# A change to a kernel

A Trainium2 kernel in Tile for eight cores. Each change is traced through the code before it is run; then its result is given, and at the end why.

## The inputs

From the reference program:

~~~python
D_MODEL = 2048
BATCH = 1
SEQ = 256
DEPTH = 2
CHUNK = 64
N_MIXERS = 2
N_HGRN_LAYERS = (DEPTH + 1) // 2
N_GMLP_LAYERS = DEPTH // 2
HGRN_EXPAND = 128
HGRN_HEADS = D_MODEL // HGRN_EXPAND
FORGET_DIM = HGRN_HEADS * HGRN_EXPAND
HGRN_HEAD_V = D_MODEL // HGRN_HEADS
HGRN_IN_WIDTH = 2 * FORGET_DIM + 2 * D_MODEL
GMLP_BLOCK = 128
GMLP_HALF = D_MODEL
GMLP_GROUPS = 16
GMLP_GROUP_DIM = GMLP_HALF // GMLP_GROUPS
D_FF = 4 * D_MODEL
NORM_EPS = 1e-6
kernel_name = "hgrn2_gmlp_interleaved_trunk"
_drawn_inputs = setup_float32
def setup_float32(seed: int = 0) -> dict:
    key = jax.random.key(0)
    ks = jax.random.split(key, 16)
    f32 = jnp.float32
    nrm = lambda k, shape, scale: jax.random.normal(k, shape, f32) * scale
    return {
        "x": nrm(ks[0], (BATCH, SEQ, D_MODEL), 1.0),
        "norm_mix": 1.0 + nrm(ks[1], (DEPTH, D_MODEL), 0.05),
        "norm_mlp": 1.0 + nrm(ks[2], (DEPTH, D_MODEL), 0.05),
        "final_norm": 1.0 + nrm(ks[3], (D_MODEL,), 0.05),
        "hgrn_w_in": nrm(ks[4], (N_HGRN_LAYERS, D_MODEL, HGRN_IN_WIDTH), D_MODEL ** -0.5),
        "hgrn_w_out": nrm(ks[5], (N_HGRN_LAYERS, D_MODEL, D_MODEL), D_MODEL ** -0.5),
        "hgrn_g_norm": 1.0 + nrm(ks[6], (N_HGRN_LAYERS, HGRN_HEAD_V), 0.05),
        "hgrn_lb_logits": nrm(ks[7], (DEPTH + 1, FORGET_DIM), 0.5),
        "gmlp_w_in": nrm(ks[8], (N_GMLP_LAYERS, D_MODEL, 2 * GMLP_HALF), D_MODEL ** -0.5),
        "gmlp_w_out": nrm(ks[9], (N_GMLP_LAYERS, GMLP_HALF, D_MODEL), GMLP_HALF ** -0.5),
        "gmlp_ln_gain": 1.0 + nrm(ks[10], (N_GMLP_LAYERS, GMLP_HALF), 0.05),
        "gmlp_ln_bias": nrm(ks[11], (N_GMLP_LAYERS, GMLP_HALF), 0.02),
        "gmlp_w_spatial": nrm(ks[12], (N_GMLP_LAYERS, GMLP_GROUPS, GMLP_BLOCK, GMLP_BLOCK), GMLP_BLOCK ** -0.5),
        "gmlp_b_spatial": 1.0 + nrm(ks[13], (N_GMLP_LAYERS, GMLP_GROUPS, GMLP_BLOCK), 0.1),
        "mlp_w1": nrm(ks[14], (DEPTH, D_MODEL, D_FF), D_MODEL ** -0.5),
        "mlp_w2": nrm(ks[15], (DEPTH, D_FF, D_MODEL), D_FF ** -0.5),
    }
def setup_float32(seed=0):
    import zlib
    import numpy as np
    out = dict(_drawn_inputs(seed))
    spreads = {}
    factors = {'gmlp_ln_gain': 3.694, 'gmlp_ln_bias': 8.0}
    for name, (base, spread) in spreads.items():
        noise = np.random.default_rng([zlib.crc32(name.encode()), seed]).standard_normal(out[name].shape)
        drawn = base * np.exp(spread * noise) if base else spread * noise
        out[name] = __import__('jax').numpy.asarray(drawn.astype(out[name].dtype))
    for name, factor in factors.items():
        out[name] = (out[name] * factor).astype(out[name].dtype)
    return out
def setup_inputs():
    return {k: jnp.asarray(v).astype(jnp.bfloat16) for k, v in setup_float32(0).items()}
~~~

## The kernel

This version passes the check below. Parts that the changes do not touch are left out, as marked.

~~~python
from concourse import mybir, masks
import concourse.bass as bass
import heapq
ACT = mybir.ActivationFunctionType
OP = mybir.AluOpType
F32 = mybir.dt.float32
BF16 = mybir.dt.bfloat16
I32 = mybir.dt.int32
AX = mybir.AxisListType
EPS = 1e-6
C8 = ("core_a", "core_b", "hbm")
def input_shard_spec():
# ... lines 13 to 25 left out
def kernel(tc, ins, outs):
# ... lines 27 to 29 left out
    V, S, P, T = nc.vector, nc.scalar, nc.gpsimd, nc.tensor
    DEP = mybir.DependencyInfo(mybir.DependencyClass.Sync, mybir.DependencyReason.DATA)
    wq = []
    st = {"sem": 0, "sm": 0, "pace": 4, "hold": False, "w": 0}
    pend = []
    def pump(n=1, gate=None):
        for _ in range(min(n, len(pend))):
            _, out_ap, in_ap, small = pend.pop(0)
            d = nc.sync.dma_start(out=out_ap, in_=in_ap)
            if small:
                continue
            if len(wq) >= st["pace"]:
                tc.add_manual_dep(d.ins, wq[-st["pace"]].ins.name, DEP, reason="pace")
            if gate is not None:
                tc.add_manual_dep(d.ins, gate.ins.name, DEP, reason="gate")
                gate = None
            wq.append(d)
    def need(key):
        while any(e[0] == key for e in pend):
            pump()
    def wdma(out_ap, in_ap, key=None, small=False):
        pend.append((key, out_ap, in_ap, small))
    mmul = T.matmul
    with (
        tc.sbuf_pool(name="wp", bufs=1) as wp,
        tc.sbuf_pool(name="act", bufs=1) as ap,
        tc.psum_pool(name="ps", bufs=1) as pp,
        tc.manual_schedule(),
    ):
        def mm():
            return pp.tile([128, 512], F32, name="mm", tag="mm", bufs=5)
        def sm():
            return pp.tile([128, 512], F32, name="sm", tag="sm", bufs=3)
        def smb():
            return pp.tile([128, 1024], BF16, name="smb", tag="sm", bufs=3)
        S.preload_act_table_set("natural_log_exp_and_others")
        rmx = ap.tile([18, 128], BF16, name="rmx")
# ... lines 67 to 74 stand in the diff
        R_MLP, R_LB, R_GN, R_LNG = 0, 4, 10, 11
        S.dma_start(out=rows[4:10, :], in_=ins["hgrn_lb_logits"][:, :].rearrange("l (m p) -> (l m) p", p=128))
        S.dma_start(out=rows[0:4, :], in_=ins["norm_mlp"][:, :].rearrange("l (m p) -> (l m) p", p=128))
        S.dma_start(out=rows[10:11, :], in_=ins["hgrn_g_norm"][:, :])
        S.dma_start(out=rows[11:13, :], in_=ins["gmlp_ln_gain"][:, :].rearrange("l (m p) -> (l m) p", p=128))
        w_in = wp.tile([128, 4, 16, 256], BF16, name="w_in", tag="W", bufs=3)
        def load_wo(src, name, ks=range(0, 16, 4), t=None):
            if t is None:
                t = wp.tile([128, 16, 256], BF16, name=name, tag="WO", bufs=2)
            for k in ks:
                wdma(t[:, k:k + 4, :], src[0, 128 * k:128 * (k + 4), :].rearrange("(k p) f -> p k f", p=128), name)
            return t
        def load_w1(l):
            t = wp.tile([128, 16, 1024], BF16, name=f"w1_{l}", tag="W", bufs=3)
            for c in range(0, 1024, 256):
                for k in range(0, 16, 4):
                    wdma(t[:, k:k + 4, c:c + 256],
                         ins["mlp_w1"][l, 128 * k:128 * (k + 4), c:c + 256].rearrange("(k p) f -> p k f", p=128), ("w1", l, c // 256))
            return t
        def load_w2(l):
            t = wp.tile([128, 8, 2048], BF16, name=f"w2_{l}", tag="W", bufs=3)
            for c in range(0, 2048, 256):
                for k in range(0, 8, 4):
                    wdma(t[:, k:k + 4, c:c + 256],
# ... lines 99 to 105 stand in the diff
                    wdma(xo[:, hf, :], ins["x"][0, 128 * hf:128 * hf + 128, bass.ds(pid * 256, 256)], small=True)
            for k in range(0, 16, 4):
                wdma(w_in[:, qi, k:k + 4, :],
                     ins["hgrn_w_in"][0, 128 * k:128 * (k + 4), bass.ds(pid * 256 + 2048 * qo, 256)].rearrange("(k p) f -> p k f", p=128))
        pump(99)
# ... lines 111 to 115 left out
        lnb = ap.tile([128, 256], BF16, name="lnb")
        wdma(lnb[:], ins["gmlp_ln_bias"][0:1, :].broadcast_to([128, 256]), small=True)
        grow = ap.tile([128, 256], BF16, name="grow")
# ... lines 119 to 125 stand in the diff
        onesb = ap.tile([128, 512], BF16, name="onesb")
        V.memset(onesb[:], 1.0)
        onesf = ap.tile([128, 128], F32, name="onesf")
        V.memset(onesf[:], 1.0)
        epst = ap.tile([128, 1], F32, name="epst")
        V.memset(epst[:], EPS)
# ... lines 132 to 135 left out
        identf = ap.tile([128, 128], F32, name="identf")
        V.tensor_copy(out=identf[:], in_=identb[:])
        def halves(t):
            return [t[:, 2048 * hf:2048 * hf + 2048].rearrange("p (r f) -> p r f", r=8) for hf in range(2)]
        xs_t = [ap.tile([128, 4096], BF16, name=f"xs{i}") for i in range(3)]
        xs = [halves(t) for t in xs_t]
        xT = xs_t[1][:].rearrange("p (k t) -> p k t", k=16)
        xsm = [ap.tile([128, 8, 2], F32, name=f"xsm{i}") for i in range(11)]
        shared = [t[:] for t in xs_t] + [t[:] for t in xsm]
        with tc.collective(replica_groups=[list(range(8))], shared_outs=shared, sems=40) as cc:
            def ag(dst, src, **how):
                s = cc.sems[st["sem"]]
                st["sem"] += 1
                inc = cc.remote_dma_broadcast_einops(dst, src, remote_sem=s, **(how or {"repeat": "R p f -> S p R f"}))
                cc.wait_inc(s, inc, acquire=[dst])
# ... lines 151 to 161 left out
            def bc_row(col, dst, eng=None):
                dg = ap.tile([128, 128], F32, name="dg", tag="dg", bufs=2)
                V.tensor_scalar(out=dg[:], in0=identf[:], scalar1=col, scalar2=None, op0=OP.mult)
                p_ = sm()
# ... lines 166 to 170 left out
            hp = hp_cm.__enter__()
            Et = [hp.tile([128, 2, 8, 128], BF16, name=f"Et{hf}") for hf in range(2)]
            for hf in range(2):
                V.memset(Et[hf][:], 0.0)
            def warm_up(n):
                warm = sm() if st["w"] else mm()
                for _ in range(n):
                    T.matmul(warm[:, 0:512], lhsT=onesb[:, 0:128], rhs=onesb[:], start=True, stop=True)
            warm_up(4)
            prx = smb()
            T.transpose(prx[:, 0:16], rmx[0:16, :], identb[0:16, 0:16])
            pmx = ap.tile([128, 16], F32, name="pmx")
            V.tensor_copy(out=pmx[:], in_=prx[:, 0:16])
            pmx1 = ap.tile([128, 2], F32, name="pmx1")
            def g_mix(l, m):
                return pmx1[:, m:m + 1]
# ... lines 187 to 216 stand in the diff
            lbe = ap.tile([128, 3, 2], F32, name="lbe")
            lbs = ap.tile([128, 2], F32, name="lbs")
# ... lines 219 to 237 stand in the diff
                V.tensor_tensor(out=lbm[:], in0=lbm[:], in1=lg[2], op=OP.max)
                for j in range(3):
                    P.tensor_tensor(out=lbe[:, j, :], in0=lg[j], in1=lbm[:], op=OP.subtract)
                S.activation(out=lbe[:], in_=lbe[:], func=ACT.Exp)
                P.tensor_tensor(out=lbs[:], in0=lbe[:, 0, :], in1=lbe[:, 1, :], op=OP.add)
                P.tensor_tensor(out=lbs[:], in0=lbs[:], in1=lbe[:, 2, :], op=OP.add)
# ... lines 244 to 249 stand in the diff
                px = smb()
                for m in range(2):
                    for hf in range(2):
                        T.transpose(px[:, 256 * m + 128 * hf:256 * m + 128 * hf + 128], xo[:, hf, 128 * m:128 * m + 128], identb[:])
                S.activation(out=h0[:].rearrange("p m t -> p (m t)"), in_=px[:, 0:512], func=ACT.Copy)
# ... lines 255 to 274 stand in the diff
            Lq = qc
            qt = ht("qt", BF16)
            gs, gc = [ht(n) for n in ("gs", "gc")]
            Lg = gc
            vt = hp.tile([128, 2, 256], BF16, name="vt")
            kd = hp.tile([128, 2, 128], BF16, name="kd")
# ... lines 281 to 286 stand in the diff
                (P if hf else V).tensor_tensor(out=bp[:, :, SL[hf]], in0=b[:, :, SL[hf]], in1=u[:, :, SL[hf]], op=OP.add)
            def decay(hf, i2):
                t0 = 128 * hf
                n = 32 * (i2 + 1)
                D = hp.tile([128, 2, 2, 128], F32, name="D", tag="D", bufs=2)
                r = b[:, :, t0 + 32 * i2 + 7:t0 + 32 * i2 + 24:16].unsqueeze(3).to_broadcast([128, 2, 2, n])
# ... lines 293 to 303 stand in the diff
                sl = SL[hf]
                (P if hf else V).tensor_tensor(out=A1[:, :, sl], in0=b[:, :, sl], in1=Lq[:, :, sl], op=OP.subtract)
            def q_arg2(hf):
                sl = SL[hf]
                V.tensor_tensor(out=A2[:, :, sl].rearrange("p h (i j) -> p h i j", j=16), in0=A1[:, :, sl].rearrange("p h (i j) -> p h i j", j=16),
                                in1=b[:, :, 128 * hf + 7:128 * hf + 128:16].unsqueeze(3).to_broadcast([128, 2, 8, 16]), op=OP.subtract)
            def q_exp(hf):
                S.activation(out=A2[:, :, SL[hf]], in_=A2[:, :, SL[hf]], func=ACT.Exp)
            def q_tilde(hf):
# ... lines 313 to 323 stand in the diff
                psc = sm()
                for h in range(2):
                    for i in range(8):
                        T.matmul(psc[:, 128 * h + 16 * i:128 * h + 16 * i + 16], lhsT=Et[hf][:, h, i, :],
                                 rhs=qt[:, h, 128 * hf + 16 * i:128 * hf + 16 * i + 16], start=True, stop=True)
                V.copy_predicated(out=sct[hf][:].rearrange("p h t -> p (h t)"), mask=cmask[:].rearrange("p h t -> p (h t)").bitcast(I32), data=psc[:, 0:256])
# ... lines 330 to 435 stand in the diff
            class Task:
                def __init__(self, gen, at):
                    self.gen, self.done, self.val = gen, False, None
# ... lines 439 to 449 left out
            def spend(us):
                clk["t"] += us
                run_due()
# ... lines 453 to 459 left out
            def kslice(t, kt):
                return t[:, kt // 2, 128 * (kt % 2):128 * (kt % 2) + 128]
            def sumsq(h, sl):
# ... lines 463 to 465 left out
                p_ = sm()
# ... lines 467 to 475 left out
            def rsqrt_col(ss):
                r = ms_eps(ss)
                q = ap.tile([128, 1], F32, name="rsq", tag="rsq", bufs=8)
                P.tensor_tensor(out=q[:], in0=r[:], in1=mhalf[:], op=OP.pow)
                return q
            def out_proj_pe(W, src):
                need("w_out" if W is w_out else "wgo")
                pw = [mm(), mm()]
                for m in range(2):
                    for kt in range(16):
                        mmul(pw[m][:, 0:128], lhsT=W[:, kt, 128 * m:128 * m + 128], rhs=kslice(src, kt), start=(kt == 0), stop=(kt == 15))
                    spend(1.05)
                return pw
            def out_proj_post(pw, hold, holdg, gain, hf, hnew, dst, after):
                sl = SL[hf]
# ... lines 491 to 498 stand in the diff
                yield 2.0
                t = yield from sumsq(hnew, sl)
                yield 6.0
# ... lines 502 to 505 left out
            def s2_row(r, hf):
                s2 = ap.tile([128, 128], F32, name="s2", tag="s2", bufs=2)
                dg = ap.tile([128, 128], F32, name="dg", tag="dg", bufs=2)
                V.tensor_scalar(out=dg[:], in0=identf[:], scalar1=r[:], scalar2=None, op0=OP.mult)
                for m in range(2):
                    P.tensor_scalar(out=h1g[:, m, SL[hf]], in0=h1[:, m, SL[hf]], scalar1=g_mix(1, m), scalar2=None, op0=OP.mult)
                yield 1.5
                p_ = sm()
                T.matmul(p_[:, 0:128], lhsT=onesf[:], rhs=dg[:], start=True, stop=True)
                S.activation(out=s2[:], in_=p_[:, 0:128], func=ACT.Copy)
                return s2
            def mlp_up(W, src):
                aT = ap2.tile([128, 8, 128], BF16, name="aT", tag="aT", bufs=2)
                def evac(f, n, p_):
# ... lines 520 to 537 stand in the diff
                for c in range(8):
                    need(("w2", 0, c))
                ptf = pt[:].rearrange("p s f -> p (s f)")
                groups = [((0,), (1,))] + [((2, 3),)] + [(tuple(range(c, c + 4)),) for c in (4, 8)] + [((12, 13),), ((14, 15),)]
                for gi in part:
                    banks = [(cts, mm()) for cts in groups[gi]]
                    n = 0
                    if len(banks) == 2:
                        for k in range(8):
                            for cts, p_ in banks:
                                mmul(p_[:, 0:128], lhsT=W[:, k, 128 * cts[0]:128 * cts[0] + 128], rhs=aT[:, k, :], start=(k == 0), stop=(k == 7))
                        spend(1.05)
                    else:
                        cts, p_ = banks[0]
                        for j, ct in enumerate(cts):
                            for k in range(8):
                                mmul(p_[:, 128 * j:128 * j + 128], lhsT=W[:, k, 128 * ct:128 * ct + 128], rhs=aT[:, k, :], start=(k == 0), stop=(k == 7))
                            if j % 2 == 1:
                                spend(1.05)
                    for bi, (cts, p_) in enumerate(banks):
                        w = 128 * len(cts)
                        o = ptf[:, 128 * cts[0]:128 * cts[0] + w]
                        if (gi + bi) % 2 == 0:
                            S.activation(out=o, in_=p_[:, 0:w], func=ACT.Copy)
                        else:
                            V.tensor_copy(out=o, in_=p_[:, 0:w])
            def new_ptk():
                return ap2.tile([128, 8, 128], BF16, name="ptk", tag="ptk", bufs=2)
            def fin_down(aT, pt, part, s0, n, eng):
                W = w2[1][:].rearrange("p k (s m f) -> p k s m f", s=8, m=2)
                for c in range(s0, s0 + n):
                    need(("w2", 1, c))
                p_ = mm()
# ... lines 571 to 580 left out
            def rs_sum(rs, s2, on_pe):
                sm_ = ap2.tile([128, 2, 128], F32, name="rsum", tag="rsum", bufs=1)
                s2b = s2[:].unsqueeze(1).to_broadcast([128, 2, 128])
                if on_pe:
                    p_ = sm()
# ... lines 586 to 592 left out
            h1 = ap.tile([128, 2, 256], F32, name="h1", tag="h", bufs=3)
            h1g = ap.tile([128, 2, 256], F32, name="h1g", tag="hgp3", bufs=1)
            tk1 = []
            for hf in range(2):
                pw = out_proj_pe(w_out, xs[0][hf])
                tk1.append(spawn(out_proj_post(pw, h0, h0g, lambda m: g_mlp(0, m), hf, h1, xs[2][hf], s2_row)))
# ... lines 599 to 603 left out
            for qi, qo in enumerate((1, 0)):
                for k in range(0, 16, 4):
                    wdma(wg[:, qi, k:k + 4, :],
                         ins["gmlp_w_in"][0, 128 * k:128 * (k + 4), bass.ds(pid * 256 + 2048 * qo, 256)].rearrange("(k p) f -> p k f", p=128), ("wg", qi))
# ... lines 608 to 615 stand in the diff
                sl = SL[hf]
                a2a(xs[1][hf], pt[:])
                yield 3.4
                s2 = join(tk1[hf])
                sm_ = rs_sum(xs[1][hf], s2, hf == 0)
                yield 1.5 if hf == 0 else 2.6
                hg = ap.tile([128, 256], BF16, name="hg", tag="hg", bufs=4)
                for m in range(2):
                    V.scalar_tensor_tensor(out=hg[:, 128 * m:128 * m + 128], in0=sm_[:, m, :], scalar=g_mix(1, m), in1=h1g[:, m, sl], op0=OP.mult, op1=OP.add)
                ag(xs[0][hf], hg[:])
                V.tensor_tensor(out=h2[:, :, sl], in0=sm_[:], in1=h1[:, :, sl], op=OP.add)
                yield 0.5
                t = yield from sumsq(h2, sl)
                for m in range(2):
                    P.tensor_scalar(out=h2g[:, m, sl], in0=h2[:, m, sl], scalar1=g_mlp(1, m), scalar2=None, op0=OP.mult)
                yield 3.0
                return rsqrt_col(small_recv(t, 1)[:])
            def new_pt():
                return ap2.tile([128, 8, 256], BF16, name="pt", tag="pt", bufs=1)
# ... lines 635 to 649 left out
            def gmlp_in(hf, rc):
                src = xs[0][hf]
# ... lines 652 to 671 left out
            def gmlp_mix(hf, rc, pv, pu, u_ready):
# ... lines 673 to 679 left out
                dg = ap.tile([128, 128], F32, name="dg", tag="dg", bufs=2)
                V.tensor_scalar(out=dg[:], in0=identf[:], scalar1=rc[:], scalar2=None, op0=OP.mult)
                yield 0.6
                p_ = sm()
# ... lines 684 to 716 left out
            def tok_major(r, hf):
                p_ = sm()
# ... lines 719 to 753 left out
            def store(hf, t):
                sr = ap.tile([128, 1], F32, name="fss", tag="fss", bufs=2)
                V.tensor_reduce(out=sr[:], in_=t.rearrange("p r n -> p (r n)"), axis=AX.X, op=OP.add)
# ... lines 757 to 759 left out
                for r0 in (0, 4):
                    for p in range(2):
                        src = dpart(1, hf, p)[:, r0:r0 + 4, :]
                        if (r0, p) == (4, 0):
                            S.activation(out=ot[:, r0:r0 + 4, p, :], in_=src, func=ACT.Copy, scale=rc[:])
                        else:
# ... lines 766 to 787 stand in the diff
            fin_down(aA, p1, 1, 0, 4, V)
            join(kgB)
            gout(1)
            fin_down(aA, p0, 0, 4, 4, S)
            k1 = spawn(post1(0, p0, 0, ssf[0]))
            run_due()
# ... lines 794 to 800 stand in the diff
            fin_down(aB, p0, 0, 0, 4, S)
            fin_down(aB, p0, 0, 4, 4, V)
            k1 = spawn(post1(1, p0, 0, ssf[1]))
            run_due()
            fin_down(aB, p1, 1, 0, 4, S)
            fin_down(aB, p1, 1, 4, 2, S)
            fin_down(aB, p1, 1, 6, 2, V)
# ... lines 808 to 812 left out
~~~

## The check

Each version is built for the chip and then run in the instruction-level simulator with its race detector on. The run must end, and the outputs must be finite and agree with the reference within bounds. A version can fail by a data race, a semaphore race, a deadlock, NaN or inf, wrong values, a read of memory that it has not written, or a refusal by the build. The simulator fills memory that was never written with NaN and refuses most reads of bytes that still belong to an earlier tile. Tile gives a tile its slot at its first write; tiles of one tag take their slots in the order in which the code first writes them, while other ready work may be reordered; a deadlock over slots is found when the kernel is built. The race detector takes semaphore waits and drains, with what follows from them, as order. Queue order serves between TensorE's matmuls and transposes, except in the row-tile case below; on another engine it does not order a compute instruction's write after an earlier compute instruction's read, whatever the distance. It also counts as data races, when nothing orders them, two engines on one PSUM bank and 32-partition quadrant, reads included; two matmuls from different row tiles of one tiling mode into one bank and quadrant; and two Pool instructions in which different Q7 cores both read or both write the same 16 partitions, the cores being counted from each operand's start partition. A wait on an engine's compute instruction covers its earlier compute instructions. Most reads of SBUF or PSUM bytes last written under another tensor's name are refused, padding included.

## Change 1, to the kernel above

~~~diff
--- before.py
+++ after.py
@@ -67,8 +67,8 @@
         S.dma_start(out=rmx[0:16, :], in_=ins["norm_mix"][0, :].rearrange("(k p) -> k p", p=128))
         xf_t = wp.tile([128, 16384], BF16, name="xf", tag="W", bufs=3)
         xf = xf_t[:, 0:4096].rearrange("p (c h f) -> p c h f", c=2, h=2)
-        for ch in range(2):
-            for hf in range(2):
+        for hf in range(2):
+            for ch in range(2):
                 wdma(xf[:, ch, hf, :], ins["x"][0, 128 * hf:128 * hf + 128, 1024 * ch:1024 * ch + 1024])
         pump(99)
         rows = ap.tile([32, 128], BF16, name="rows")
@@ -99,7 +99,7 @@
                          ins["mlp_w2"][l, 128 * k:128 * (k + 4), c:c + 256].rearrange("(k p) f -> p k f", p=128), ("w2", l, c // 256))
             return t
         xo = ap.tile([128, 2, 256], BF16, name="xo")
-        for qi, qo in enumerate((1, 0, 3, 2)):
+        for qi, qo in enumerate((1, 0, 2, 3)):
             if qi == 2:
                 wdma(rmx[16:18, :], ins["norm_mix"][1, bass.ds(pid * 256, 256)].rearrange("(k p) -> k p", p=128), small=True)
                 for hf in range(2):
@@ -119,7 +119,7 @@
         wdma(grow[:], ins["final_norm"][:].rearrange("(o f) -> o f", o=1).broadcast_to([128, 256]), small=True)
         w1 = [load_w1(0), None]
         w2 = [load_w2(0), None]
-        pump(4 + 4 + 8)
+        pump(999)
         identb = ap.tile([128, 128], BF16, name="identb")
         masks.make_identity(nc, identb[:])
         hp_cm = tc.sbuf_pool(name="hg", bufs=1)
@@ -187,30 +187,6 @@
             ssp = ap.tile([128, 2, 2], F32, name="ssp")
             par = ap.tile([128, 13], F32, name="par")
             pr = sm()
-            for n, (ch, hf) in enumerate(((0, 0), (0, 1), (1, 0), (1, 1))):
-                px = smb()
-                for k in range(8):
-                    T.transpose(px[:, 128 * k:128 * k + 128], xf[:, ch, hf, 128 * k:128 * k + 128], identb[:])
-                dst = xT[:, 8 * ch:8 * ch + 8, 128 * hf:128 * hf + 128]
-                pxv = px[:].rearrange("p (k t) -> p k t", k=8)
-                warm_up(1)
-                gx = pmx[:, 8 * ch:8 * ch + 8].unsqueeze(2).to_broadcast([128, 8, 128])
-                V.tensor_tensor(out=dst, in0=pxv, in1=gx, op=OP.mult)
-                junk = ap.tile([128, 1024], BF16, name="junk", tag="junk", bufs=1)
-                S.activation(out=junk[:], in_=xf[:, ch, hf, :], func=ACT.Square, accum_out=ssp[:, hf, ch:ch + 1])
-                if n == 2:
-                    T.matmul(pr[:, 0:13], lhsT=rows[0:13, :], rhs=identb[0:13, 0:13], start=True, stop=True)
-                    S.activation(out=par[:], in_=pr[:, 0:13], func=ACT.Copy)
-            os_ = [ap.tile([128, 256], BF16, name=f"os{hf}") for hf in range(2)]
-            sct = [hp.tile([128, 2, 128], BF16, name=f"sct{hf}") for hf in range(2)]
-            for hf in range(2):
-                P.memset(sct[hf][:], 0.0)
-            cmask = ap.tile([128, 2, 128], F32, name="cmask")
-            P.memset(cmask[:], 1.0)
-            P.affine_select(out=cmask[:], in_=cmask[:], compare_op=OP.is_ge, fill=0.0, base=0,
-                            pattern=[[0, 2], [1, 128]], channel_multiplier=-1)
-            h0 = ap.tile([128, 2, 256], F32, name="h0", tag="h", bufs=3)
-            h0g = ap.tile([128, 2, 256], F32, name="h0g", tag="hgp", bufs=1)
             rc0 = ap.tile([128, 2], F32, name="rc0")
             rsb0 = ap.tile([128, 256], F32, name="rsb0")
             lbm = ap.tile([128, 2], F32, name="lbm")
@@ -219,19 +195,21 @@
             lb = ap.tile([128, 2], F32, name="lb")
             oml = ap.tile([128, 2], F32, name="oml")
             SL = [slice(0, 128), slice(128, 256)]
-            def rs0_chain():
-                P.tensor_tensor(out=rc0[:], in0=ssp[:, :, 0], in1=ssp[:, :, 1], op=OP.add)
-                S.activation(out=rc0[:], in_=rc0[:], func=ACT.Ln, bias=epst[:], scale=1.0 / 2048)
-                S.activation(out=rc0[:], in_=rc0[:], func=ACT.Exp, scale=-0.5)
+            def rc_chain(hf):
+                P.tensor_tensor(out=rc0[:, hf:hf + 1], in0=ssp[:, hf, 0:1], in1=ssp[:, hf, 1:2], op=OP.add)
+                S.activation(out=rc0[:, hf:hf + 1], in_=rc0[:, hf:hf + 1], func=ACT.Ln, bias=epst[:], scale=1.0 / 2048)
+                S.activation(out=rc0[:, hf:hf + 1], in_=rc0[:, hf:hf + 1], func=ACT.Exp, scale=-0.5)
+            def rc_diag(hf):
+                dg = ap.tile([128, 128], F32, name="dg", tag="dg", bufs=2)
+                V.tensor_scalar(out=dg[:], in0=identf[:], scalar1=rc0[:, hf:hf + 1], scalar2=None, op0=OP.mult)
+                return dg
+            def rc_row(hf, dg):
                 p_ = sm()
-                dgs = []
-                for hf in range(2):
-                    dg = ap.tile([128, 128], F32, name="dg", tag="dg", bufs=2)
-                    V.tensor_scalar(out=dg[:], in0=identf[:], scalar1=rc0[:, hf:hf + 1], scalar2=None, op0=OP.mult)
-                    dgs.append(dg)
-                for hf in range(2):
-                    T.matmul(p_[:, SL[hf]], lhsT=onesf[:], rhs=dgs[hf][:], start=True, stop=True)
-                V.tensor_copy(out=rsb0[:], in_=p_[:, 0:256])
+                T.matmul(p_[:, 0:128], lhsT=onesf[:], rhs=dg[:], start=True, stop=True)
+                if hf == 0:
+                    S.activation(out=rsb0[:, SL[hf]], in_=p_[:, 0:128], func=ACT.Copy)
+                else:
+                    V.tensor_copy(out=rsb0[:, SL[hf]], in_=p_[:, 0:128])
             def params():
                 lg = [par[:, R_LB + 2 * j:R_LB + 2 * j + 2] for j in range(3)]
                 V.tensor_tensor(out=lbm[:], in0=lg[0], in1=lg[1], op=OP.max)
@@ -244,6 +222,36 @@
                 P.tensor_tensor(out=lbs[:], in0=lbs[:], in1=mone[:].to_broadcast([128, 2]), op=OP.pow)
                 P.tensor_tensor(out=lb[:], in0=lbe[:, 0, :], in1=lbs[:], op=OP.mult)
                 P.tensor_scalar(out=oml[:], in0=lb[:], scalar1=-1.0, scalar2=1.0, op0=OP.mult, op1=OP.add)
+            dgs = [None, None]
+            for n, (ch, hf) in enumerate(((0, 0), (1, 0), (0, 1), (1, 1))):
+                px = smb()
+                for k in range(8):
+                    T.transpose(px[:, 128 * k:128 * k + 128], xf[:, ch, hf, 128 * k:128 * k + 128], identb[:])
+                dst = xT[:, 8 * ch:8 * ch + 8, 128 * hf:128 * hf + 128]
+                pxv = px[:].rearrange("p (k t) -> p k t", k=8)
+                warm_up(1)
+                gx = pmx[:, 8 * ch:8 * ch + 8].unsqueeze(2).to_broadcast([128, 8, 128])
+                V.tensor_tensor(out=dst, in0=pxv, in1=gx, op=OP.mult)
+                junk = ap.tile([128, 1024], BF16, name="junk", tag="junk", bufs=1)
+                S.activation(out=junk[:], in_=xf[:, ch, hf, :], func=ACT.Square, accum_out=ssp[:, hf, ch:ch + 1])
+                if n == 1:
+                    rc_chain(0)
+                if n == 2:
+                    T.matmul(pr[:, 0:13], lhsT=rows[0:13, :], rhs=identb[0:13, 0:13], start=True, stop=True)
+                    S.activation(out=par[:], in_=pr[:, 0:13], func=ACT.Copy)
+                    params()
+                    dgs[0] = rc_diag(0)
+            rc_chain(1)
+            os_ = [ap.tile([128, 256], BF16, name=f"os{hf}") for hf in range(2)]
+            sct = [hp.tile([128, 2, 128], BF16, name=f"sct{hf}") for hf in range(2)]
+            for hf in range(2):
+                P.memset(sct[hf][:], 0.0)
+            cmask = ap.tile([128, 2, 128], F32, name="cmask")
+            P.memset(cmask[:], 1.0)
+            P.affine_select(out=cmask[:], in_=cmask[:], compare_op=OP.is_ge, fill=0.0, base=0,
+                            pattern=[[0, 2], [1, 128]], channel_multiplier=-1)
+            h0 = ap.tile([128, 2, 256], F32, name="h0", tag="h", bufs=3)
+            h0g = ap.tile([128, 2, 256], F32, name="h0g", tag="hgp", bufs=1)
             def g_mlp(l, m):
                 return par[:, R_MLP + 2 * l + m:R_MLP + 2 * l + m + 1]
             def own_columns():
@@ -255,20 +263,28 @@
                 pr = sm()
                 T.matmul(pr[:, 0:2], lhsT=rmx[0:18, :], rhs=identb[0:18, 16:18], start=True, stop=True)
                 S.activation(out=pmx1[:], in_=pr[:, 0:2], func=ACT.Copy)
+            def own_gain():
                 for m in range(2):
                     P.tensor_scalar(out=h0g[:, m, :], in0=h0[:, m, :], scalar1=g_mlp(0, m), scalar2=None, op0=OP.mult)
             def ht(name, dt=F32):
                 tag = {"A1": "fs", "A2": "e1", "gs": "M1"}.get(name, name)
                 return hp.tile([128, 2, 256], dt, name=name, tag=tag, bufs=1)
-            def mms(ps, q_, kts, nh, hf=None, h0_=0):
+            def proj(ps, q_, kts, hf, heads):
                 for kt in kts:
-                    for h in range(h0_, h0_ + nh):
-                        rhs = xT[:, kt, :] if hf is None else xT[:, kt, SL[hf]]
-                        o = ps[h][:, 0:256] if hf is None else ps[0][:, 128 * h:128 * h + 128]
-                        mmul(o, lhsT=w_in[:, q_, kt, 128 * h:128 * h + 128], rhs=rhs, start=(kt == 0), stop=(kt == 15))
+                    for h in heads:
+                        o = ps[h][:, 0:128] if len(ps) == 2 else ps[0][:, 128 * h:128 * h + 128]
+                        mmul(o, lhsT=w_in[:, q_, kt, 128 * h:128 * h + 128], rhs=xT[:, kt, SL[hf]], start=(kt == 0), stop=(kt == 15))
+            def evac(dst, ps, hf):
+                sl = SL[hf]
+                if len(ps) == 2:
+                    for h in range(2):
+                        V.tensor_tensor(out=dst[:, h, sl], in0=ps[h][:, 0:128], in1=rsb0[:, sl], op=OP.mult)
+                else:
+                    V.tensor_tensor(out=dst[:, :, sl], in0=ps[0][:, 0:256].rearrange("p (h t) -> p h t", h=2),
+                                    in1=rsb0[:, sl].unsqueeze(1).to_broadcast([128, 2, 128]), op=OP.mult)
             def mmi(ps, kts, hf):
                 for kt in kts:
-                    mmul(ps[:, 0:256], lhsT=xT[:, kt, SL[hf]], rhs=w_in[:, 3, kt, :], start=(kt == 0), stop=(kt == 15))
+                    mmul(ps[:, 0:256], lhsT=xT[:, kt, SL[hf]], rhs=w_in[:, 2, kt, :], start=(kt == 0), stop=(kt == 15))
             fs, e1, L1, M1, b, u = [ht(n) for n in ("fs", "e1", "L1", "M1", "b", "u")]
             bp = u
             qs, qc, A1, A2 = [ht(n) for n in ("qs", "qc", "A1", "A2")]
@@ -281,6 +297,18 @@
             kdt = hp.tile([128, 2, 128], BF16, name="kdt")
             SA = hp.tile([128, 2, 128], BF16, name="SA")
             qi_ = hp.tile([128, 2, 128], BF16, name="qi_")
+            def f_evac(hf):
+                sl = SL[hf]
+                evac(fs, pf[hf], hf)
+                V.tensor_scalar(out=fs[:, :, sl], in0=fs[:, :, sl], scalar1=-9.9, scalar2=None, op0=OP.max)
+            def f_logs(hf):
+                sl = SL[hf]
+                S.activation(out=e1[:, :, sl], in_=fs[:, :, sl], func=ACT.Exp, scale=-1.0)
+                S.activation(out=L1[:, :, sl], in_=e1[:, :, sl], func=ACT.Ln, bias=1.0)
+                P.tensor_tensor(out=u[:, :, sl], in0=fs[:, :, sl], in1=L1[:, :, sl], op=OP.add)
+            def f_logs2(hf):
+                for h in range(2):
+                    S.activation(out=M1[:, h, SL[hf]], in_=e1[:, h, SL[hf]], func=ACT.Ln, bias=1.0, scale=lb[:, h:h + 1])
             def scans(hf):
                 for h in range(2):
                     V.tensor_tensor_scan(out=b[:, h, SL[hf]], data0=M1[:, h, SL[hf]], data1=L1[:, h, SL[hf]], initial=0.0, op0=OP.add, op1=OP.subtract)
@@ -293,11 +321,12 @@
                 q_ = bp[:, :, t0:t0 + n].unsqueeze(2).to_broadcast([128, 2, 2, n])
                 V.tensor_tensor(out=D[:, :, :, 0:n], in0=r, in1=q_, op=OP.subtract)
                 return lambda: S.activation(out=Et[hf][:, :, 2 * i2:2 * i2 + 2, 0:n], in_=D[:, :, :, 0:n], func=ACT.Exp)
-            def q_silu(hf):
-                sl = SL[hf]
-                for h in range(2):
-                    V.tensor_tensor(out=qs[:, h, sl], in0=pq[h][:, sl], in1=rsb0[:, sl], op=OP.mult)
+            def q_evac(hf):
+                sl = SL[hf]
+                evac(qs, pq[hf], hf)
                 V.tensor_scalar(out=qc[:, :, sl], in0=qs[:, :, sl], scalar1=-40.0, scalar2=None, op0=OP.max)
+            def q_logs(hf):
+                sl = SL[hf]
                 S.activation(out=qc[:, :, sl], in_=qc[:, :, sl], func=ACT.Exp, scale=-1.0)
                 S.activation(out=Lq[:, :, sl], in_=qc[:, :, sl], func=ACT.Ln, bias=1.0)
             def q_arg1(hf):
@@ -313,11 +342,12 @@
                 sl = SL[hf]
                 for h in range(2):
                     V.scalar_tensor_tensor(out=qt[:, h, sl], in0=qs[:, h, sl], scalar=oml[:, h:h + 1], in1=A2[:, h, sl], op0=OP.mult, op1=OP.mult)
-            def gate(hf, pg):
-                sl = SL[hf]
-                V.tensor_tensor(out=gs[:, :, sl], in0=pg[:, 0:256].rearrange("p (h t) -> p h t", h=2),
-                                in1=rsb0[:, sl].unsqueeze(1).to_broadcast([128, 2, 128]), op=OP.mult)
+            def g_evac(hf):
+                sl = SL[hf]
+                evac(gs, pg[hf], hf)
                 V.tensor_scalar(out=gc[:, :, sl], in0=gs[:, :, sl], scalar1=-40.0, scalar2=None, op0=OP.max)
+            def g_logs(hf):
+                sl = SL[hf]
                 S.activation(out=gc[:, :, sl], in_=gc[:, :, sl], func=ACT.Exp, scale=-1.0)
                 S.activation(out=Lg[:, :, sl], in_=gc[:, :, sl], func=ACT.Ln, bias=1.0)
             def scores(hf):
@@ -330,106 +360,125 @@
             def vout(hf, pv):
                 S.activation(out=vt[:, hf, :], in_=pv[:, 0:256], func=ACT.Copy, scale=rc0[:, hf:hf + 1])
             def attend(hf):
-                po = mm()
+                po = sm()
                 for h in range(2):
                     T.matmul(po[:, 128 * h:128 * h + 128], lhsT=vt[:, hf, 128 * h:128 * h + 128], rhs=sct[hf][:, h, :], start=True, stop=(hf == 0))
                     if hf == 1:
                         T.matmul(po[:, 128 * h:128 * h + 128], lhsT=SA[:, h, :], rhs=qi_[:, h, :], start=False, stop=True)
                 sq = hp.tile([128, 256], BF16, name="sq", tag="sq", bufs=2)
                 S.activation(out=sq[:], in_=po[:, 0:256], func=ACT.Square)
-                t1 = hp.tile([128, 2, 128], F32, name="t1", tag="t1", bufs=1)
-                V.scalar_tensor_tensor(out=t1[:], in0=po[:, 0:256].rearrange("p (h t) -> p h t", h=2), scalar=par[:, R_GN:R_GN + 1], in1=gs[:, :, SL[hf]], op0=OP.mult, op1=OP.mult)
-                return sq, t1
-            def onorm(hf, sq, t1, act=(None, None), dve=(None, None)):
-                run = lambda f: f() if f else None
+                return po, sq
+            def norm_log(sq):
                 pb = sm()
                 T.matmul(pb[:, 0:256], lhsT=onesb[:, 0:128], rhs=sq[:], start=True, stop=True)
                 Lo = hp.tile([128, 2, 128], F32, name="Lo", tag="Lo", bufs=1)
                 S.activation(out=Lo[:].rearrange("p h t -> p (h t)"), in_=pb[:, 0:256], func=ACT.Ln, bias=epst[:], scale=1.0 / 128)
-                run(dve[0])
-                run(act[0])
+                return Lo
+            def gated(hf, po):
+                t1 = hp.tile([128, 2, 128], F32, name="t1", tag="t1", bufs=1)
+                V.scalar_tensor_tensor(out=t1[:], in0=po[:, 0:256].rearrange("p (h t) -> p h t", h=2), scalar=par[:, R_GN:R_GN + 1], in1=gs[:, :, SL[hf]], op0=OP.mult, op1=OP.mult)
+                return t1
+            def norm_exp(hf, Lo):
                 V.scalar_tensor_tensor(out=Lo[:], in0=Lo[:], scalar=0.5, in1=Lg[:, :, SL[hf]], op0=OP.mult, op1=OP.add)
                 S.activation(out=Lo[:], in_=Lo[:], func=ACT.Exp, scale=-1.0)
-                run(dve[1])
-                o = V.tensor_tensor(out=os_[hf][:].rearrange("p (h t) -> p h t", h=2), in0=t1[:], in1=Lo[:], op=OP.mult)
+            def o_out(hf, t1, Lo):
+                V.tensor_tensor(out=os_[hf][:].rearrange("p (h t) -> p h t", h=2), in0=t1[:], in1=Lo[:], op=OP.mult)
                 ag(xs[0][hf], os_[hf][:])
-                if hf == 0:
-                    pump(6, o)
             st["w"] = 1
-            pf = [mm(), mm()]
-            mms(pf, 0, range(0, 13), 2)
-            rs0_chain()
-            mms(pf, 0, range(13, 16), 2)
-            params()
-            pq = [mm(), mm()]
-            mms(pq, 1, range(0, 8), 2)
+            A, B = 0, 1
+            K16 = range(16)
+            pf, pq, pg = [None, None], [None, None], [None, None]
+            pf[A] = [mm(), mm()]
+            proj(pf[A], 0, range(12), A, (0, 1))
+            rc_row(A, dgs[0])
+            proj(pf[A], 0, range(12, 16), A, (0, 1))
+            f_evac(A)
+            f_logs(A)
+            f_logs2(A)
+            dgs[1] = rc_diag(B)
+            pf[B] = [mm()]
+            proj(pf[B], 0, K16, B, (0,))
+            rc_row(B, dgs[1])
+            proj(pf[B], 0, K16, B, (1,))
+            scans(A)
+            pq[A] = [mm(), mm()]
+            proj(pq[A], 1, K16, A, (0, 1))
+            f_evac(B)
+            q_evac(A)
+            q_logs(A)
+            ex = [decay(A, 0), decay(A, 1)]
+            f_logs(B)
+            q_arg1(A)
+            q_arg2(A)
+            for e in ex:
+                e()
+            q_exp(A)
+            ex = [decay(A, 2), decay(A, 3)]
+            ex[0]()
+            f_logs2(B)
+            ex[1]()
+            q_tilde(A)
+            scans(B)
+            pq[B] = [mm()]
+            proj(pq[B], 1, K16, B, (0,))
+            own_columns()
+            piA = mm()
+            mmi(piA, K16, A)
+            vout(A, piA)
+            scores(A)
+            proj(pq[B], 1, K16, B, (1,))
+            poA, sqA = attend(A)
+            q_evac(B)
+            exB = [decay(B, 0), decay(B, 1)]
+            exB[0]()
+            pg[A] = [mm(), mm()]
+            proj(pg[A], 3, range(12), A, (0, 1))
+            LoA = norm_log(sqA)
+            proj(pg[A], 3, range(12, 16), A, (0, 1))
+            q_logs(B)
+            q_arg1(B)
+            own_gain()
             for h in range(2):
-                V.tensor_tensor(out=fs[:, h, :], in0=pf[h][:, 0:256], in1=rsb0[:], op=OP.mult)
-            V.tensor_scalar(out=fs[:], in0=fs[:], scalar1=-9.9, scalar2=None, op0=OP.max)
-            S.activation(out=e1[:], in_=fs[:], func=ACT.Exp, scale=-1.0)
-            S.activation(out=L1[:], in_=e1[:], func=ACT.Ln, bias=1.0)
-            for h in range(2):
-                S.activation(out=M1[:, h, :], in_=e1[:, h, :], func=ACT.Ln, bias=1.0, scale=lb[:, h:h + 1])
-            for hf in range(2):
-                P.tensor_tensor(out=u[:, :, SL[hf]], in0=fs[:, :, SL[hf]], in1=L1[:, :, SL[hf]], op=OP.add)
-            mms(pq, 1, range(8, 16), 2)
-            own_columns()
-            scans(0)
-            scans(1)
-            q_silu(0)
-            for i2 in range(4):
-                decay(0, i2)()
-            q_arg1(0)
-            q_arg2(0)
-            q_exp(0)
-            pgA = mm()
-            mms([pgA], 2, range(16), 1, 0, 0)
-            mms([pgA], 2, range(16), 1, 0, 1)
-            gate(0, pgA)
-            piA = mm()
-            mmi(piA, range(16), 0)
-            q_tilde(0)
-            vout(0, piA)
-            q_silu(1)
-            scores(0)
-            pgB = mm()
-            mms([pgB], 2, range(12), 1, 1, 0)
-            q_arg1(1)
-            decay(1, 0)()
-            ex = [decay(1, 1)]
-            sqA = attend(0)
-            def kd_exp(h):
                 S.activation(out=kd[:, h, :], in_=bp[:, h, 0:128], func=ACT.Exp, scale=-1.0, bias=b[:, h, 127:128])
-            kd_exp(0)
-            mms([pgB], 2, range(12, 16), 1, 1, 0)
-            mms([pgB], 2, range(0, 4), 1, 1, 1)
-            onorm(0, *sqA, act=(lambda: ex[0](), None), dve=(lambda: q_arg2(1), lambda: ex.append(decay(1, 2))))
-            kd_exp(1)
-            q_exp(1)
-            ex[1]()
-            S.activation(out=A1[:, :, SL[1]], in_=A1[:, :, SL[1]], func=ACT.Exp)
-            mms([pgB], 2, range(4, 16), 1, 1, 1)
-            decay(1, 3)()
-            q_tilde(1)
-            gate(1, pgB)
+            g_evac(A)
+            g_logs(A)
+            t1A = gated(A, poA)
+            exB[1]()
+            norm_exp(A, LoA)
+            exB.append(decay(B, 2))
+            o_out(A, t1A, LoA)
+            exB[2]()
+            q_arg2(B)
+            q_exp(B)
+            decay(B, 3)()
+            S.activation(out=A1[:, :, SL[B]], in_=A1[:, :, SL[B]], func=ACT.Exp)
+            q_tilde(B)
             piB = mm()
-            mmi(piB, range(0, 8), 1)
+            mmi(piB, range(0, 8), B)
             pk = smb()
             for h in range(2):
                 T.transpose(pk[:, 128 * h:128 * h + 128], kd[:, h, :], identb[:])
             V.tensor_copy(out=kdt[:].rearrange("p h s -> p (h s)"), in_=pk[:, 0:256])
-            V.tensor_tensor(out=qi_[:], in0=qs[:, :, SL[1]], in1=A1[:, :, SL[1]], op=OP.mult)
-            mmi(piB, range(8, 16), 1)
-            vout(1, piB)
-            scores(1)
+            V.tensor_tensor(out=qi_[:], in0=qs[:, :, SL[B]], in1=A1[:, :, SL[B]], op=OP.mult)
+            mmi(piB, range(8, 16), B)
+            vout(B, piB)
+            pg[B] = [mm()]
+            proj(pg[B], 3, K16, B, (0,))
+            scores(B)
             pS = sm()
             for h in range(2):
                 T.matmul(pS[:, 128 * h:128 * h + 128], lhsT=kdt[:, h, :], rhs=vt[:, 0, 128 * h:128 * h + 128], start=True, stop=True)
             for h in range(2):
                 V.tensor_scalar(out=SA[:, h, :], in0=pS[:, 128 * h:128 * h + 128], scalar1=oml[:, h:h + 1], scalar2=None, op0=OP.mult)
-            warm_up(5)
-            sqB = attend(1)
-            onorm(1, *sqB)
+            proj(pg[B], 3, range(8), B, (1,))
+            poB, sqB = attend(B)
+            proj(pg[B], 3, range(8, 16), B, (1,))
+            LoB = norm_log(sqB)
+            g_evac(B)
+            g_logs(B)
+            t1B = gated(B, poB)
+            norm_exp(B, LoB)
+            o_out(B, t1B, LoB)
             S.preload_act_table_set("gelu_and_others")
             clk = {"t": 0.0, "n": 0}
             heap = []
@@ -491,8 +540,6 @@
                 hg = ap.tile([128, 256], BF16, name="hg", tag="hg", bufs=4)
                 for m in range(2):
                     o = V.scalar_tensor_tensor(out=hg[:, 128 * m:128 * m + 128], in0=pw[m][:, 0:128], scalar=gain(m), in1=holdg[:, m, sl], op0=OP.mult, op1=OP.add)
-                if hnew is h1:
-                    pump(2 if hf == 0 else 99, o)
                 ag(dst, hg[:])
                 for m in range(2):
                     V.tensor_tensor(out=hnew[:, m, sl], in0=pw[m][:, 0:128], in1=hold[:, m, sl], op=OP.add)
@@ -520,18 +567,24 @@
                     r = ap2.tile([128, 256], F32, name="rl", tag="rl", bufs=2)
                     S.activation(out=r[:, 0:128 * n], in_=p_[:, 0:128 * n], func=ACT.Relu)
                     V.tensor_tensor(out=aT[:, f:f + n, :].rearrange("p a t -> p (a t)"), in0=r[:, 0:128 * n], in1=r[:, 0:128 * n], op=OP.mult)
-                for f in range(8):
-                    if f % 2 == 0 or f == 7:
-                        p_ = mm()
-                    need(("w1", 0 if W is w1[0] else 1, f // 2))
-                    o = 128 * (f % 2) if f < 6 else 0
-                    for kt in range(16):
-                        mmul(p_[:, o:o + 128], lhsT=W[:, kt, 128 * f:128 * f + 128], rhs=kslice(src, kt), start=(kt == 0), stop=(kt == 15))
-                    if f >= 6:
-                        evac(f, 1, p_)
-                    elif f % 2 == 1:
-                        evac(f - 1, 2, p_)
-                    spend(1.05)
+                def quarter(c):
+                    need(("w1", 0 if W is w1[0] else 1, c))
+                    for f in (2 * c, 2 * c + 1):
+                        if f % 2 == 0 or f == 7:
+                            p_ = mm()
+                        o = 128 * (f % 2) if f < 6 else 0
+                        for kt in range(16):
+                            mmul(p_[:, o:o + 128], lhsT=W[:, kt, 128 * f:128 * f + 128], rhs=kslice(src, kt), start=(kt == 0), stop=(kt == 15))
+                        if f >= 6:
+                            evac(f, 1, p_)
+                        elif f % 2 == 1:
+                            evac(f - 1, 2, p_)
+                        spend(1.05)
+                return aT, quarter
+            def mlp_up_all(W, src):
+                aT, q = mlp_up(W, src)
+                for c in range(4):
+                    q(c)
                 return aT
             def mlp_down(aT, pt, part):
                 W = w2[0]
@@ -608,8 +661,7 @@
             wgo = load_wo(ins["gmlp_w_out"], "wgo")
             w1[1] = load_w1(1)
             w2[1] = load_w2(1)
-            if not st["hold"]:
-                pump(999)
+            pump(999)
             h2 = ap.tile([128, 2, 256], F32, name="h2", tag="h", bufs=3)
             h2g = ap.tile([128, 2, 256], F32, name="h2g", tag="hgp", bufs=1)
             def post0(hf, pt):
@@ -766,22 +818,32 @@
                             V.tensor_scalar(out=ot[:, r0:r0 + 4, p, :], in0=src, scalar1=rc[:], scalar2=None, op0=OP.mult)
                     (S if r0 else nc.sync).dma_start(out=out[0, 128 * hf:128 * hf + 128, 256 * r0:256 * r0 + 1024], in_=ot[:, r0:r0 + 4, :, :].rearrange("p r m f -> p (r m f)"))
             ssf = [ap.tile([128, 2], F32, name=f"ssf{hf}") for hf in range(2)]
-            aA = mlp_up(w1[0], xs[2][0])
+            aA, qA = mlp_up(w1[0], xs[2][0])
+            qA(0)
+            qA(1)
+            aB, qB = mlp_up(w1[0], xs[2][1])
+            qB(0)
+            qA(2)
+            qB(1)
+            qA(3)
             spawn(gparams())
             pA = new_pt()
-            mlp_down(aA, pA, range(6))
+            mlp_down(aA, pA, range(3))
+            qB(2)
+            mlp_down(aA, pA, range(3, 6))
             k0A = spawn(post0(0, pA))
             run_due()
-            aB = mlp_up(w1[0], xs[2][1])
+            qB(3)
+            pB = new_pt()
+            mlp_down(aB, pB, range(3))
             kgA = gmlp_in(0, join(k0A))
-            pB = new_pt()
-            mlp_down(aB, pB, range(4))
+            mlp_down(aB, pB, (3,))
             join(kgA)
             gout(0)
             mlp_down(aB, pB, (4, 5))
             k0B = spawn(post0(1, pB))
             run_due()
-            aA = mlp_up(w1[1], xs[2][0])
+            aA = mlp_up_all(w1[1], xs[2][0])
             kgB = gmlp_in(1, join(k0B))
             p0, p1 = new_ptk(), new_ptk()
             fin_down(aA, p0, 0, 0, 4, S)
@@ -794,7 +856,7 @@
             fin_down(aA, p1, 1, 4, 4, V)
             k2 = spawn(post1(0, p1, 1, ssf[0]))
             run_due()
-            aB = mlp_up(w1[1], xs[2][1])
+            aB = mlp_up_all(w1[1], xs[2][1])
             join(k1)
             kS = spawn(store(0, join(k2)))
             p0, p1 = new_ptk(), new_ptk()
~~~

### Trace

1. Hunks, in the diff's order.
- `xf` load loops: half outer, chunk inner. Same four DMAs.
- `w_in` order becomes `(1, 0, 2, 3)`: slots 2 and 3 of `w_in` swap contents.
- `pump(4 + 4 + 8)` becomes `pump(999)`: all pending weight DMAs are issued early, `w2_0` (tag `W`) included.
- The transpose loop moves down and goes half by half; `os_`, `sct`, `cmask`, `h0`, `h0g` move after it.
- `rs0_chain` is split into `rc_chain`, `rc_diag`, `rc_row` (tags `dg`, `sm`).
- `own_columns` loses the `h0g` lines to `own_gain`.
- `mms` becomes `proj`; `evac` is new; `mmi` reads `w_in[:, 2]`.
- New `f_evac`, `f_logs`, `f_logs2`; `q_silu` and `gate` are split.
- `attend` uses `sm`; `onorm` becomes four functions.
- The main sequence is rewritten per half (tags `mm`, `sm`, `D`, and the `ht` tags).
- The `pump` in `out_proj_post` goes; `mlp_up` yields quarters; `pump(999)` loses its condition; the MLP order is interleaved.

2. Weight order. `enumerate((1, 0, 2, 3))` puts column group 2 in slot 2 and group 3 in slot 3. Before, slot 2 held group 3, read for the gate, and slot 3 held group 2, read by `mmi`. Now `mmi` reads `w_in[:, 2, kt, :]` and the gate calls are `proj(pg[A], 3, ...)`. The swap is consistent. `rmx[16:18]` and `xo` are still queued at `qi == 2`.

3. `pump(999)`. Tag `W` has `bufs=3`: `xf`, `w_in`, `w1_0`, then `w2_0` as the fourth. Does the first `w2_0` DMA block something that `xf`'s readers need? The readers are the transposes and the Square activations, on TensorE and ScalarE. They need `xf`, `identb` and `pmx`. The `xf` loads went out with the first `pump(99)`, `rmx[0:16]` is on the ScalarE queue, and the small tiles `lnb` and `grow` are queued before `load_w1`. Nothing printed that the transposes need sits behind `w2_0` on the sync queue, so this wait can be met.

4. Statistics. `rc_chain(0)` runs at `n == 1`, when the pairs (0,0) and (1,0) have filled `ssp[:, 0, 0]` and `ssp[:, 0, 1]`. `rc_chain(1)` follows (0,1) and (1,1). `params()` runs at `n == 2`, right after `par` is written. `rc_diag(0)` reads `rc0[:, 0:1]` after its chain. Both `dg` tiles have a slot, and `rc_row` writes each half of `rsb0` before that half's `evac`. This closes.

5. PSUM groups. In `pf[B] = [mm()]`, head 0 runs all 16 kt, then head 1 opens with `start=True` in the same bank. The Trainium skill's PSUM page says that `first_mm` clears the bank's bits but not its data. Head 0 is complete at kt 15, so its 128 columns stay. `pq[B]` and `pg[B]` follow the same order. `pg[A]`, whose heads alternate per kt, has two banks. This closes.

6. PSUM slots. Tag `mm`, 5: `pf[A]` takes 2, `pf[B]` 1, `pq[A]` 2, which is five. `f_evac(A)` precedes `pf[B]`, `f_evac(B)` and `q_evac(A)` precede `pq[B]`. Then `pq[B]` 1, `piA` 1, `pg[A]` 2 make four. Tag `sm`, 3: `poA` lives until `gated(A, poA)`, and only `pb` of `norm_log` is opened meanwhile. `poB` and its `pb` are the same. No cycle on these tags.

7. Tag `D`, 2 slots: `ex = [decay(A, 0), decay(A, 1)]` fills both; `for e in ex: e()` reads both before `decay(A, 2)`. For B, `exB[0]()` comes before `decay(B, 2)`, and `decay(B, 2)` comes after `exB[1]()`. `decay(B, 3)` follows `exB[2]()`. This closes.

8. Shared `ht` tags, all `bufs=1`: `{"A1": "fs", "A2": "e1", "gs": "M1"}`. A later tile may take the slot only once every access to the earlier one is done, and both halves live in one tile. Is each earlier tile dead at the later one's first write?
- `A1` on `fs`: the last `fs` access is in `f_logs(B)`, `in0=fs[:, :, sl]`. `q_arg1(A)` follows it. This closes.
- `gs` on `M1`: the last `M1` access is `scans(B)`; `g_evac(A)` comes far later. This closes.
- `A2` on `e1`: the accesses of `e1` are both lines of `f_logs`, plus `S.activation(out=M1[:, h, SL[hf]], in_=e1[:, h, SL[hf]], func=ACT.Ln, ...)` in `f_logs2`. The order is `f_logs(B)`, `q_arg1(A)`, `q_arg2(A)`, the two `e()`, `q_exp(A)`, two decays, `ex[0]()`, `f_logs2(B)`. `q_arg2(A)` is the first write of `A2`, and `f_logs2(B)` still reads `e1` after it.

9. Following the last one. `q_arg2(A)` on VectorE writes `A2[:, :, 0:128]` and needs the one `e1` slot. The release of `e1` depends on all its accessors, among them the two ScalarE activations of `f_logs2(B)`, which read `e1[:, h, 128:256]`. On ScalarE, `q_exp(A)` stands ahead of `f_logs2(B)`: `S.activation(out=A2[:, :, SL[hf]], in_=A2[:, :, SL[hf]], func=ACT.Exp)`. It reads what `q_arg2(A)` writes. The Trainium skill's PSUM page calls ScalarE and VectorE queues strict FIFO. So VectorE waits for `f_logs2(B)`, that stands behind `q_exp(A)`, and `q_exp(A)` waits for VectorE.

10. Can reordering break the cycle? The block runs under `tc.manual_schedule()`, so the written order is what the queues get. `ex[0]()`, also ahead of `f_logs2(B)`, reads a `D` that VectorE writes after `q_arg2(A)`, a second path of the same cycle. Writing only half A of `A2` does not help, since the slot belongs to the whole tile. In the old order every `M1` activation came before `q_arg2(0)`, so `e1` was dead there. The cycle is in the code on every schedule.

11. Remaining places. `own_gain` reads `h0` and `par` after `own_columns`. `kd` reads `bp[:, h, 0:128]` and `b[:, h, 127:128]`, both written by `scans(A)`. In `mlp_up`, each even `f` opens a new `mm` tile, and the quarters evacuate at once; `aT` has two slots for `aA` and `aB`. `pB` reuses the one `pt` slot after `post0(0, pA)` has been started by `run_due()`, and its send of `pA` is that task's first action. Nothing here comes earlier than step 9.

12. Ranking. The slot cycle on tag `e1` between `e1` and `A2` is certain and is met while the schedule is built, before any value is computed. No data race or wrong value stands ahead of it. The forecast is a deadlock over slots, found at the build.

Verdict before the run: it deadlocks (chance of passing: 4 in 100).

### Result

The version deadlocked.

~~~text
concourse.bass_interp.DeadlockException: Deadlock detected!
Tile A2_346 (needed by I-490, InstTensorTensor from kernel.py::337) is waiting for a slot of tag 'e1' of pool 'hg' (bufs=1); all of that tag's slots are held by e1_338.
If the tiles on a line above must be live at the same time, raise bufs= for their tag or give some of them another tag.
Core 0, ins I-493, InstActivation from kernel.py::340 deadlocked waiting for instruction I-490, InstTensorTensor from kernel.py::337 to complete in instruction I-493
Core 0, ins I-495, InstTensorTensor from kernel.py::322 deadlocked waiting for instruction I-490, InstTensorTensor from kernel.py::337 to start in instruction I-495
Core 0, ins I-497, InstTensorTensor from kernel.py::322 deadlocked waiting for instruction I-495, InstTensorTensor from kernel.py::322 to start in instruction I-497
Core 0, ins I-498, InstActivation from kernel.py::323 deadlocked waiting for instruction I-495, InstTensorTensor from kernel.py::322 to complete in instruction I-498
Core 0, ins I-498, InstActivation from kernel.py::323 deadlocked waiting for instruction I-493, InstActivation from kernel.py::340 to start in instruction I-498
Core 0, ins I-499, InstActivation from kernel.py::311 deadlocked waiting for instruction I-498, InstActivation from kernel.py::323 to start in instruction I-499
Core 0, ins I-500, InstActivation from kernel.py::311 deadlocked waiting for instruction I-499, InstActivation from kernel.py::311 to start in instruction I-500
Core 0, ins I-501, InstActivation from kernel.py::323 deadlocked waiting for instruction I-497, InstTensorTensor from kernel.py::322 to complete in instruction I-501
Core 0, ins I-501, InstActivation from kernel.py::323 deadlocked waiting for instruction I-500, InstActivation from kernel.py::311 to start in instruction I-501
Core 0, ins I-502, InstTensorScalarPtr from kernel.py::344 deadlocked waiting 
~~~

## Trying a fix

Steps 8 and 9 found it: I-490 is `q_arg2(A)`, wanting `e1_338`'s slot for `A2_346`; I-493 is `q_exp(A)`; I-499 and I-500 are `f_logs2(B)`, behind it and I-498. The message is cut at I-502. `f_logs2(B)` must precede `q_arg2(A)`, which needs no more space.

~~~diff
--- before.py
+++ after.py
@@ -409,4 +409,5 @@
             ex = [decay(A, 0), decay(A, 1)]
             f_logs(B)
+            f_logs2(B)
             q_arg1(A)
             q_arg2(A)
@@ -416,5 +417,4 @@
             ex = [decay(A, 2), decay(A, 3)]
             ex[0]()
-            f_logs2(B)
             ex[1]()
             q_tilde(A)
~~~

Every reader of `e1` now stands before the first write of `A2`, and none of them needs `A2`, so the slot can be released. `M1` half B is still written before `scans(B)`, and `gs` still comes after it. Tag `D` keeps two live tiles at most, and no SBUF is added. The remaining risk is a second fault hidden so far, in the early `pump(999)`, the interleaved MLP order or the left-out lines. Chance of passing: 77 in 100.

The patched version passed the check.

The run confirms that the reorder cures the fault: the patched version builds and passes, though it was not run on a chip. "`f_logs2(B)` must precede `q_arg2(A)`" holds only while `A2` shares the slot of `e1`. Even with the shared slot it asks for more than the printed waits do: they need `f_logs2(B)` ahead of `q_exp(A)` on ScalarE, though only the order of the patch was run. The patch gives up the place of `f_logs2(B)` behind `q_exp(A)` and `ex[0]()`, so the exponentials of half A up to `ex[0]()` now queue behind these two logarithms of half B as well. No other printed place needs the same mend.

## Why change 1 failed

The rule that decides the case is the check's: a tile takes its slot at its first write. With `bufs=1`, Tile frees that slot only after every access of the earlier tile, whichever columns the accesses touch.

Before the change, all `M1` activations, for both halves, were written before the first `q_arg2(0)`. So `e1` was dead by then, and the shared tag was harmless.

On a chip. The build stops while the instructions are being ordered, so no program exists and nothing reaches a chip.

The trace in hindsight. The forecast was right, by the real cause. Step 8 found it by listing the last access of each shared tag.

Step 1 is false in "`onorm` becomes four functions": it becomes three, `norm_log`, `norm_exp` and `o_out`, while `gated` takes its lines from `attend`. Step 3 is false where it says that the transposes and the Square activations need `pmx`: the reader of `pmx` is the VectorE product that drains `px`. The verdict rests on neither.

Step 10 leaned on a guess about `tc.manual_schedule()`; the results agree with it. Its last sentence, that the cycle is there "on every schedule", is false: `f_logs2(B)` needs nothing of `A2`, so a schedule that put it ahead of `q_exp(A)` on ScalarE would not have the cycle. Steps 3 and 6 rest partly on left-out lines. The first build stopped without testing their later slots; the patched version, which keeps those lines, ran to the end and passed.

To carry over. When a kernel is split into halves that interleave, check for every pair of tiles sharing a one-buffer tag that no access of the earlier tile, over both halves, has to wait for the first write of the later one, through data or through its engine's queue. Writing the last such access before that first write, as the patch does, is one way to be safe. Another is to give the later tile a tag of its own, or the tag more buffers, where space allows.
